# Placement of the token-major key copies in the VectorE schedule of the gated delta-net mixer (M1)

A Trainium2 kernel in raw Bass, reviewed for correctness before it was run.

## The reference

~~~python
import math
import jax
import jax.numpy as jnp
from jax import lax
import numpy as np
D_MODEL = 1024
BATCH = 1
SEQ = 256
DEPTH = 2
F32 = jnp.float32
DN_ALPHA = (2.0 * DEPTH) ** 0.25
DN_BETA = (8.0 * DEPTH) ** -0.25
LN_EPS = 1e-5
A_WIDTH = D_MODEL // 2
A_HEADS = 4
A_VDIM = A_WIDTH // A_HEADS
A_QKDIM = A_VDIM // 2
A_COLS = 3 * A_WIDTH
A_QBLOCK = 128
A_NORM_EPS = 1e-5
B_WIDTH = D_MODEL // 2
B_HEAD = 64
B_HEADS = B_WIDTH // B_HEAD
B_LORA_W = 64
B_LORA_A = 64
B_LORA_G = 128
B_COLS = 3 * B_WIDTH + B_LORA_W + B_LORA_A + B_LORA_G
B_SPLITS = (B_WIDTH, 2 * B_WIDTH, 3 * B_WIDTH, 3 * B_WIDTH + B_LORA_W, 3 * B_WIDTH + B_LORA_W + B_LORA_A)
B_LNX_EPS = 64e-5
C_DK = 128
C_DV = 128
C_KHEADS = D_MODEL // 128
C_VHEADS = 2 * C_KHEADS
C_QK_W = C_KHEADS * C_DK
C_V_W = C_VHEADS * C_DV
C_QKV_W = 2 * C_QK_W + C_V_W
C_COLS = C_QKV_W + C_V_W + 2 * C_VHEADS
C_SPLITS = (C_QKV_W, C_QKV_W + C_V_W, C_QKV_W + C_V_W + C_VHEADS)
C_CONV = 4
C_CHUNK = 64
C_NORM_EPS = 1e-6
N_EXPERTS = 64
TOP_K = 8
N_GROUPS = 8
TOPK_GROUPS = 4
D_EXPERT = D_MODEL // 4
ROUTE_SCALE = 2.5
MOE_BLOCK = 128
kernel_name = 'hybrid_diffattn_rwkv7_gdn_moe'
def layer_norm(x, g, b):
    xf = x.astype(F32)
    mu = jnp.mean(xf, -1, keepdims=True)
    var = jnp.mean(jnp.square(xf - mu), -1, keepdims=True)
    return ((xf - mu) * lax.rsqrt(var + LN_EPS) * g + b).astype(x.dtype)
def rms_norm(x, g, eps):
    xf = x.astype(F32)
    return xf * lax.rsqrt(jnp.mean(jnp.square(xf), -1, keepdims=True) + eps) * g
def l2_normalize(x, eps=1e-6):
    xf = x.astype(F32)
    return xf * lax.rsqrt(jnp.sum(jnp.square(xf), -1, keepdims=True) + eps)
def token_shift(p):
    return jnp.pad(p, ((0, 0), (1, 0), (0, 0)))[:, :-1]
def alibi_slopes(n):
    return jnp.asarray(np.array([2.0 ** (-8.0 * (i + 1) / n) for i in range(n)], dtype=np.float32))
def swiglu(h, wg, wu, wd):
    return (jax.nn.silu(h @ wg) * (h @ wu)) @ wd
def causal_depthwise_conv(x, w):
    kw, ch = w.shape
    return lax.conv_general_dilated(x, w[:, None, :].astype(x.dtype), window_strides=(1,), padding=[(kw - 1, 0)], dimension_numbers=('NWC', 'WIO', 'NWC'), feature_group_count=ch)
def blocked_diff_softmax(q, k, v, lam, slopes):
    bn, s = q.shape[0], q.shape[1]
    nb = s // A_QBLOCK
    scale = A_QKDIM ** -0.5
    pos_k = jnp.arange(s)
    qb = jnp.moveaxis(q.reshape(bn, nb, A_QBLOCK, A_HEADS, 2, A_QKDIM), 1, 0)
    def one_block(args):
        q_blk, i = args
        pos_q = i * A_QBLOCK + jnp.arange(A_QBLOCK)
        dist = (pos_q[:, None] - pos_k[None, :]).astype(F32)
        sc = jnp.einsum('bqhcd,bkhcd->bhcqk', q_blk, k).astype(F32) * scale
        sc = sc - slopes[None, :, None, None, None] * dist
        sc = jnp.where(dist >= 0, sc, -jnp.inf)
        p = jax.nn.softmax(sc, axis=-1)
        attn = p[:, :, 0] - lam * p[:, :, 1]
        return jnp.einsum('bhqk,bkhd->bqhd', attn.astype(v.dtype), v)
    out = lax.map(one_block, (qb, jnp.arange(nb)))
    return jnp.moveaxis(out, 0, 1).reshape(bn, s, A_HEADS, A_VDIM)
def diff_attention_group(pa, lam_params, norm_g, layer_idx):
    bn, s, _ = pa.shape
    q, k, v = jnp.split(pa, 3, axis=-1)
    q = q.reshape(bn, s, A_HEADS, 2, A_QKDIM)
    k = k.reshape(bn, s, A_HEADS, 2, A_QKDIM)
    v = v.reshape(bn, s, A_HEADS, A_VDIM)
    lam_init = 0.8 - 0.6 * math.exp(-0.3 * layer_idx)
    lp = lam_params.astype(F32)
    lam = jnp.exp(jnp.sum(lp[0] * lp[1])) - jnp.exp(jnp.sum(lp[2] * lp[3])) + lam_init
    o = blocked_diff_softmax(q, k, v, lam, alibi_slopes(A_HEADS))
    o = rms_norm(o, norm_g, A_NORM_EPS) * (1.0 - lam_init)
    return o.reshape(bn, s, A_WIDTH).astype(pa.dtype)
def rwkv7_scan(r, w_log, k, v, kk, a):
    bn, s, h, n = r.shape
    decay = jnp.exp(-jnp.exp(w_log.astype(F32)))
    xs = tuple(jnp.moveaxis(t.astype(F32), 1, 0) for t in (r, decay, k, v, kk, a))
    def step(state, inp):
        r_t, d_t, k_t, v_t, kk_t, a_t = inp
        sa = jnp.einsum('bhvk,bhk->bhv', state, -kk_t)
        state = state * d_t[:, :, None, :] + sa[..., None] * (kk_t * a_t)[:, :, None, :] + v_t[..., None] * k_t[:, :, None, :]
        return state, jnp.einsum('bhvk,bhk->bhv', state, r_t)
    _, ys = lax.scan(step, jnp.zeros((bn, h, n, n), F32), xs)
    return jnp.moveaxis(ys, 0, 1)
def rwkv7_group(pb, mix, w0, w2, a0, a2, g2, k_k, k_a, r_k, lnx_g, lnx_b):
    bn, s, _ = pb.shape
    pb = pb + (token_shift(pb) - pb) * mix
    r, k, v, xw, xa, xg = jnp.split(pb, B_SPLITS, axis=-1)
    w_log = -jax.nn.softplus(-(w0 + jnp.tanh(xw) @ w2)) - 0.5
    a = jax.nn.sigmoid(a0 + xa @ a2)
    g = jax.nn.sigmoid(xg) @ g2
    def hd(t):
        return t.reshape(bn, s, B_HEADS, B_HEAD)
    def hp(t):
        return t.reshape(B_HEADS, B_HEAD)
    r, k, v, w_log, a = hd(r), hd(k), hd(v), hd(w_log), hd(a)
    kk = l2_normalize(k * hp(k_k))
    k = k * (1.0 + (a - 1.0) * hp(k_a))
    y = rwkv7_scan(r, w_log, k, v, kk, a)
    mu = jnp.mean(y, -1, keepdims=True)
    var = jnp.mean(jnp.square(y - mu), -1, keepdims=True)
    y = (y - mu) * lax.rsqrt(var + B_LNX_EPS) * hp(lnx_g) + hp(lnx_b)
    y = y + jnp.sum(r * k * hp(r_k), -1, keepdims=True) * v
    return (y.reshape(bn, s, B_WIDTH) * g).astype(pb.dtype)
def attn_rwkv_mixer(x, w_in, a_lambda, a_norm_g, b_mix, b_w0, b_w2, b_a0, b_a2, b_g2, b_k_k, b_k_a, b_r_k, b_lnx_g, b_lnx_b, w_out, layer_idx):
    p = x @ w_in
    ya = diff_attention_group(p[..., :A_COLS], a_lambda, a_norm_g, layer_idx)
    yb = rwkv7_group(p[..., A_COLS:], b_mix, b_w0, b_w2, b_a0, b_a2, b_g2, b_k_k, b_k_a, b_r_k, b_lnx_g, b_lnx_b)
    return jnp.concatenate([ya, yb], axis=-1) @ w_out
def chunk_gated_delta_rule(q, k, v, g, beta):
    bn, s, h, dk = q.shape
    dv = v.shape[-1]
    n = s // C_CHUNK
    def chunks(t):
        return jnp.swapaxes(t.astype(F32).reshape((bn, n, C_CHUNK, h) + t.shape[3:]), 2, 3)
    q, k, v, g, beta = chunks(q), chunks(k), chunks(v), chunks(g), chunks(beta)
    g = jnp.cumsum(g, axis=-1)
    tri = jnp.tril(jnp.ones((C_CHUNK, C_CHUNK), bool))
    strict = jnp.tril(jnp.ones((C_CHUNK, C_CHUNK), bool), -1)
    decay = jnp.exp(jnp.where(tri, g[..., :, None] - g[..., None, :], -jnp.inf))
    kb = k * beta[..., None]
    lower = jnp.where(strict, jnp.einsum('bnhid,bnhjd->bnhij', kb, k) * decay, 0.0)
    rhs = jnp.concatenate([v * beta[..., None], kb * jnp.exp(g)[..., None]], axis=-1)
    sol = lax.linalg.triangular_solve(jnp.eye(C_CHUNK, dtype=F32) + lower, rhs, left_side=True, lower=True, unit_diagonal=True)
    u, w = sol[..., :dv], sol[..., dv:]
    attn = jnp.where(tri, jnp.einsum('bnhid,bnhjd->bnhij', q, k) * decay, 0.0)
    q_dec = q * jnp.exp(g)[..., None]
    k_dec = k * jnp.exp(g[..., -1:] - g)[..., None]
    g_last = jnp.exp(g[..., -1])
    def step(state, inp):
        u_c, w_c, q_c, k_c, a_c, gl = inp
        v_new = u_c - jnp.einsum('bhcd,bhde->bhce', w_c, state)
        o = jnp.einsum('bhcd,bhde->bhce', q_c, state) + jnp.einsum('bhij,bhje->bhie', a_c, v_new)
        state = state * gl[..., None, None] + jnp.einsum('bhcd,bhce->bhde', k_c, v_new)
        return state, o
    xs = tuple(jnp.moveaxis(t, 1, 0) for t in (u, w, q_dec, k_dec, attn, g_last))
    _, o = lax.scan(step, jnp.zeros((bn, h, dk, dv), F32), xs)
    return o.transpose(1, 0, 3, 2, 4).reshape(bn, s, h, dv)
def gated_deltanet_mixer(x, w_in, conv_w, a_log, dt_bias, norm_g, w_out):
    bn, s, _ = x.shape
    p = x @ w_in
    qkv, z, b, a = jnp.split(p, C_SPLITS, axis=-1)
    qkv = jax.nn.silu(causal_depthwise_conv(qkv, conv_w))
    q, k, v = jnp.split(qkv, (C_QK_W, 2 * C_QK_W), axis=-1)
    rep = C_VHEADS // C_KHEADS
    q = jnp.repeat(l2_normalize(q.reshape(bn, s, C_KHEADS, C_DK)) * (C_DK ** -0.5), rep, axis=2)
    k = jnp.repeat(l2_normalize(k.reshape(bn, s, C_KHEADS, C_DK)), rep, axis=2)
    v = v.reshape(bn, s, C_VHEADS, C_DV)
    beta = jax.nn.sigmoid(b.astype(F32))
    g = -jnp.exp(a_log.astype(F32)) * jax.nn.softplus(a.astype(F32) + dt_bias)
    o = chunk_gated_delta_rule(q, k, v, g, beta)
    o = rms_norm(o, norm_g, C_NORM_EPS) * jax.nn.silu(z.reshape(bn, s, C_VHEADS, C_DV).astype(F32))
    return o.reshape(bn, s, C_V_W).astype(x.dtype) @ w_out
def moe_ffn(x, router_w, router_b, exp_gate, exp_up, exp_down, sh_gate, sh_up, sh_down):
    bn, s, d = x.shape
    t = bn * s
    h = x.reshape(t, d)
    scores = jax.nn.sigmoid((h @ router_w).astype(F32))
    choice = scores + router_b
    per_group = N_EXPERTS // N_GROUPS
    grp_score = jnp.sum(lax.top_k(choice.reshape(t, N_GROUPS, per_group), 2)[0], axis=-1)
    _, gidx = lax.top_k(grp_score, TOPK_GROUPS)
    gmask = jnp.any(gidx[..., None] == jnp.arange(N_GROUPS), axis=1)
    choice = jnp.where(jnp.repeat(gmask, per_group, axis=1), choice, -jnp.inf)
    _, eidx = lax.top_k(choice, TOP_K)
    gate = jnp.take_along_axis(scores, eidx, axis=1)
    gate = gate / jnp.sum(gate, -1, keepdims=True) * ROUTE_SCALE
    tk = t * TOP_K
    flat_e = eidx.reshape(tk)
    flat_tok = jnp.repeat(jnp.arange(t, dtype=jnp.int32), TOP_K)
    flat_g = gate.reshape(tk)
    order = jnp.argsort(flat_e)
    e_sorted = flat_e[order]
    counts = jnp.bincount(flat_e, length=N_EXPERTS)
    start = jnp.cumsum(counts) - counts
    padded = (counts + MOE_BLOCK - 1) // MOE_BLOCK * MOE_BLOCK
    pend = jnp.cumsum(padded)
    pstart = pend - padded
    dest = pstart[e_sorted] + jnp.arange(tk, dtype=jnp.int32) - start[e_sorted]
    n_blocks = (tk + N_EXPERTS * (MOE_BLOCK - 1) + MOE_BLOCK - 1) // MOE_BLOCK
    npad = n_blocks * MOE_BLOCK
    slot_tok = jnp.full((npad,), t, jnp.int32).at[dest].set(flat_tok[order])
    slot_gate = jnp.zeros((npad,), F32).at[dest].set(flat_g[order])
    block_e = jnp.minimum(jnp.searchsorted(pend, jnp.arange(n_blocks) * MOE_BLOCK, side='right'), N_EXPERTS - 1)
    h_pad = jnp.concatenate([h, jnp.zeros((1, d), h.dtype)], axis=0)
    def expert_block(args):
        tok, e = args
        return swiglu(h_pad[tok], exp_gate[e], exp_up[e], exp_down[e])
    yb = lax.map(expert_block, (slot_tok.reshape(n_blocks, MOE_BLOCK), block_e)).reshape(npad, d)
    routed = jnp.zeros((t + 1, d), F32).at[slot_tok].add(yb.astype(F32) * slot_gate[:, None])[:t]
    shared = swiglu(h, sh_gate, sh_up, sh_down)
    return (routed.astype(x.dtype) + shared).reshape(bn, s, d)
def setup_inputs(seed: int = 0) -> dict:
    key = jax.random.key(seed)
    ks = iter(jax.random.split(key, 96))
    def nrm(shape, scale):
        return jax.random.normal(next(ks), shape, F32) * scale
    def unif(shape, lo, hi):
        return jax.random.uniform(next(ks), shape, F32, lo, hi)
    def gain(n):
        return 1.0 + nrm((n,), 0.02)
    def bias(n):
        return nrm((n,), 0.02)
    def moe_params(pfx):
        out = {}
        out[pfx + 'router_w'] = nrm((D_MODEL, N_EXPERTS), D_MODEL ** -0.5)
        out[pfx + 'router_b'] = nrm((N_EXPERTS,), 0.01)
        out[pfx + 'exp_gate'] = nrm((N_EXPERTS, D_MODEL, D_EXPERT), D_MODEL ** -0.5)
        out[pfx + 'exp_up'] = nrm((N_EXPERTS, D_MODEL, D_EXPERT), D_MODEL ** -0.5)
        out[pfx + 'exp_down'] = nrm((N_EXPERTS, D_EXPERT, D_MODEL), DN_BETA * D_EXPERT ** -0.5)
        out[pfx + 'sh_gate'] = nrm((D_MODEL, D_EXPERT), D_MODEL ** -0.5)
        out[pfx + 'sh_up'] = nrm((D_MODEL, D_EXPERT), D_MODEL ** -0.5)
        out[pfx + 'sh_down'] = nrm((D_EXPERT, D_MODEL), DN_BETA * D_EXPERT ** -0.5)
        return out
    inp = {}
    inp['x'] = nrm((BATCH, SEQ, D_MODEL), 1.0)
    inp['l0_w_in'] = nrm((D_MODEL, A_COLS + B_COLS), D_MODEL ** -0.5)
    inp['l0_a_lambda'] = nrm((4, A_QKDIM), 0.1)
    inp['l0_a_norm_g'] = gain(A_VDIM)
    inp['l0_b_mix'] = unif((B_COLS,), 0.0, 1.0)
    inp['l0_b_w0'] = unif((B_WIDTH,), -2.0, 1.0)
    inp['l0_b_w2'] = nrm((B_LORA_W, B_WIDTH), B_LORA_W ** -0.5)
    inp['l0_b_a0'] = unif((B_WIDTH,), -0.5, 0.5)
    inp['l0_b_a2'] = nrm((B_LORA_A, B_WIDTH), B_LORA_A ** -0.5)
    inp['l0_b_g2'] = nrm((B_LORA_G, B_WIDTH), B_LORA_G ** -0.5)
    inp['l0_b_k_k'] = 0.85 + nrm((B_WIDTH,), 0.05)
    inp['l0_b_k_a'] = 1.0 + nrm((B_WIDTH,), 0.05)
    inp['l0_b_r_k'] = nrm((B_WIDTH,), 0.1)
    inp['l0_b_lnx_g'] = gain(B_WIDTH)
    inp['l0_b_lnx_b'] = bias(B_WIDTH)
    inp['l0_w_out'] = nrm((A_WIDTH + B_WIDTH, D_MODEL), DN_BETA * (A_WIDTH + B_WIDTH) ** -0.5)
    inp['l0_ln1_g'] = gain(D_MODEL)
    inp['l0_ln1_b'] = bias(D_MODEL)
    inp.update(moe_params('l0_'))
    inp['l0_ln2_g'] = gain(D_MODEL)
    inp['l0_ln2_b'] = bias(D_MODEL)
    inp['l1_w_in'] = nrm((D_MODEL, C_COLS), D_MODEL ** -0.5)
    inp['l1_conv_w'] = nrm((C_CONV, C_QKV_W), C_CONV ** -0.5)
    inp['l1_a_log'] = jnp.log(unif((C_VHEADS,), 1.0, 16.0))
    dt = jnp.exp(unif((C_VHEADS,), math.log(1e-3), math.log(1e-1)))
    inp['l1_dt_bias'] = dt + jnp.log(-jnp.expm1(-dt))
    inp['l1_norm_g'] = gain(C_DV)
    inp['l1_w_out'] = nrm((C_V_W, D_MODEL), DN_BETA * C_V_W ** -0.5)
    inp['l1_ln1_g'] = gain(D_MODEL)
    inp['l1_ln1_b'] = bias(D_MODEL)
    inp.update(moe_params('l1_'))
    inp['l1_ln2_g'] = gain(D_MODEL)
    inp['l1_ln2_b'] = bias(D_MODEL)
    return inp
def reference(x, l0_w_in, l0_a_lambda, l0_a_norm_g, l0_b_mix, l0_b_w0, l0_b_w2, l0_b_a0, l0_b_a2, l0_b_g2, l0_b_k_k, l0_b_k_a, l0_b_r_k, l0_b_lnx_g, l0_b_lnx_b, l0_w_out, l0_ln1_g, l0_ln1_b, l0_router_w, l0_router_b, l0_exp_gate, l0_exp_up, l0_exp_down, l0_sh_gate, l0_sh_up, l0_sh_down, l0_ln2_g, l0_ln2_b, l1_w_in, l1_conv_w, l1_a_log, l1_dt_bias, l1_norm_g, l1_w_out, l1_ln1_g, l1_ln1_b, l1_router_w, l1_router_b, l1_exp_gate, l1_exp_up, l1_exp_down, l1_sh_gate, l1_sh_up, l1_sh_down, l1_ln2_g, l1_ln2_b):
    mix_params = (
        (l0_w_in, l0_a_lambda, l0_a_norm_g, l0_b_mix, l0_b_w0, l0_b_w2, l0_b_a0, l0_b_a2, l0_b_g2, l0_b_k_k, l0_b_k_a, l0_b_r_k, l0_b_lnx_g, l0_b_lnx_b, l0_w_out),
        (l1_w_in, l1_conv_w, l1_a_log, l1_dt_bias, l1_norm_g, l1_w_out),
    )
    norm_params = ((l0_ln1_g, l0_ln1_b, l0_ln2_g, l0_ln2_b), (l1_ln1_g, l1_ln1_b, l1_ln2_g, l1_ln2_b))
    moe_params = (
        (l0_router_w, l0_router_b, l0_exp_gate, l0_exp_up, l0_exp_down, l0_sh_gate, l0_sh_up, l0_sh_down),
        (l1_router_w, l1_router_b, l1_exp_gate, l1_exp_up, l1_exp_down, l1_sh_gate, l1_sh_up, l1_sh_down),
    )
    for layer in range(DEPTH):
        if layer % 2 == 0:
            m = attn_rwkv_mixer(x, *mix_params[layer], layer_idx=layer)
        else:
            m = gated_deltanet_mixer(x, *mix_params[layer])
        ln1_g, ln1_b, ln2_g, ln2_b = norm_params[layer]
        x = layer_norm(DN_ALPHA * x + m, ln1_g, ln1_b)
        x = layer_norm(DN_ALPHA * x + moe_ffn(x, *moe_params[layer]), ln2_g, ln2_b)
    return x
_drawn_inputs = setup_inputs
def setup_inputs(seed=0):
    import zlib
    import numpy as np
    out = dict(_drawn_inputs(seed))
    spreads = {}
    factors = {'l1_norm_g': 3.621, 'l1_ln2_g': 3.01, 'l1_ln2_b': 2.844}
    for name, (base, spread) in spreads.items():
        noise = np.random.default_rng([zlib.crc32(name.encode()), seed]).standard_normal(out[name].shape)
        drawn = base * np.exp(spread * noise) if base else spread * noise
        out[name] = jnp.asarray(drawn.astype(out[name].dtype))
    for name, factor in factors.items():
        out[name] = (out[name] * factor).astype(out[name].dtype)
    return out
~~~

## The kernel before

This version deadlocked:

~~~text
DeadlockException: Deadlock detected!
simulate(): machine quiescent with 36 timeline(s) still parked — deadlock:
  core 0 I-355: parked on SemWait { wait: SyncWait { sync_type: semaphore, id: 142, ant_name: Some("uw_out"), wait_mode: sem_ge_imm, wait_value: Some(4), wait_reg: None }, receive_overhead_ns: 0 }
  core 0 I-3880: parked on DeviceAcquire { device: Engine { engine: PE, component: WAIT_STAGE }, role: OTHER, parts: DeviceParts { mask: 65535, mode: 0 } }
  core 0 I-3880: parked on SemWait { wait: SyncWait { sync_type: semaphore, id: 160, ant_name: Some("k_tm_ready"), wait_mode: sem_ge_imm, wait_value: Some(2), wait_reg: None }, receive_overhead_ns: 29 }
  core 0 I-3881: parked on DeviceAcquire { device: Engine { engine: PE, component: WAIT_STAGE }, role: OTHER, parts: DeviceParts { mask: 65535, mode: 0 } }
  core 0 I-3882: parked on DeviceAcquire { device: Engine { engine: PE, component: WAIT_STAGE }, role: OTHER, parts: DeviceParts { mask: 65535, mode: 0 } }
  core 0 I-3883: parked on DeviceAcquire { device: Engine { engine: PE, component: WAIT_STAGE }, role: OTHER, parts: DeviceParts { mask: 65535, mode: 0 } }
  core 0 I-3884: parked on DeviceAcquire { device: Engine { engine: PE, component: WAIT_STAGE }, role: OTHER, parts: DeviceParts { mask: 65535, mode: 0 } }
  core 0 I-3885: parked on DeviceAcquire { device: Engine { engine: PE, component: WAIT_STAGE }, role: OTHER, parts: DeviceParts { mask: 65535, mode: 0 } }
[cut]
~~~

Parts that the change does not touch are left out, as marked.

~~~python
import math
from contextlib import ExitStack, contextmanager
import numpy as np
import concourse.bass as bass
from concourse import mybir
F32 = mybir.dt.float32
F32R = mybir.dt.float32r
I32 = mybir.dt.int32
ALU = mybir.AluOpType
ACT = mybir.ActivationFunctionType
AX = mybir.AxisListType.X
P = 128
SEQ, D = 256, 1024
TT = SEQ // P
KT = D // P
ALPHA = 4.0 ** 0.25
LN_EPS = 1e-5
NE, NG, GE, TOPG = 64, 8, 8, 4
DE = D // 4
SLOTS = 64
ROUNDS = SEQ // SLOTS
ROUTE_SCALE = 2.5
EPI = 4
ITERS = NE // EPI
O_ITERS = (ROUNDS - 1) * ITERS
PCOLS = ROUNDS * NE + EPI
FAR = 1e30
RING = 4
WIDE = 4096
NARROW = 2048
CH = WIDE // KT
C_ID, C_STRICT, C_INCL, C_ONES, C_TRIU = 0, 128, 256, 384, 512
C_LVL = 640
LEVELS = 6
C_HALF = C_LVL + LEVELS * P
C_SEG = C_HALF + P
C_LOW = C_SEG + P
C_IOTA = C_LOW + P
C_G8 = C_IOTA + SLOTS
C_HEAD = C_G8 + NG * NG
C_END = C_HEAD + 32
SLOPES = [2.0 ** (-8.0 * (i + 1) / 4) for i in range(4)]
MIX_ARENA = 20016
XL1_AT = 14336
XL0_AT, XL0B_AT = 7184, 18448
N_M = {"M0": 9, "M1": 16}
# ... lines 47 to 70 left out
OVER = ["onehot_ready", "gated_ready", "gathered", "gathered_lo", "gathered_hi", "gate_up_done", "silu_ready", "act_ready", "gates_turned", "gates_out",
        "pair_turned", "turned_ready", "down_done", "y_lo", "y_hi", "pair_combined", "wide_used", "narrow_used"
        ] + [f"{ring}_loaded{n}" for ring in ("wide", "narrow") for n in range(RING)]
class Sems(dict):
# ... lines 75 to 77 left out
    def __missing__(self, name):
        self[name] = self.ctx.enter_context(self.nc.semaphore(name))
# ... lines 80 to 82 left out
def build_program(nc, a, out, stages=("M0", "E0", "M1", "E1")):
    with ExitStack() as ctx:
        S = Sems(nc, ctx)
        def sb(name, shape, dt=F32):
            return ctx.enter_context(nc.sbuf_tensor(name, shape, dt))
# ... lines 88 to 94 left out
        def rounded(name, *dims, dt=F32R):
            return under[-1].enter_context(nc.sbuf_tensor(name, [P, *dims], dt))
# ... lines 97 to 124 left out
        ps = ctx.enter_context(nc.psum_tensor("ps", [P, 8, 512], F32))
# ... lines 126 to 183 left out
        ROOT = {name: n + 1 for n, name in enumerate(x for st in stages for x in roots.get(st, []) + ["ln_" + st])}
# ... lines 185 to 196 left out
        UNITS = {"M0": 13, "M1": 24}
# ... lines 198 to 245 left out
        KR = area(8208, 4, 2, SEQ)
# ... lines 247 to 277 left out
        N = [area(1024 * i, 4, SEQ, base=nflat) for i in range(8)]
        X, XT_, T1, QT = (area(2048 * i, 16, P, base=nflat) for i in range(4))
        w12 = wide[:, 1:3, :].rearrange("p a b -> p (a b)")
        G_ = area(0, TT, 512, base=w12)
        BV = area(1024, TT, 512, base=w12)
        U_ = area(2048, TT, 512, base=w12)
        Yr = area(3072, TT, 8, 64, base=w12)
        XKT = area(4096, TT, 4, P, base=w12)
        Sbd = area(5120, 4, P, base=w12)
        Ytmp = area(5632, TT, 8, 64, base=w12)
        EM = math.exp(-0.5)
        STEP = {name: n + 1 for names in (
# ... lines 290 to 336 left out
        def solve_pe(pe, s):
            mm = nc.tensor.matmul
            X, XT, T1 = X_of(s)
            Q = QT_of(s)
# ... lines 341 to 372 left out
        def solve_dve(dve, v, s):
            X, XT, T1 = X_of(s)
            Q = QT_of(s)
# ... lines 376 to 556 left out
        def m0_act(act):
            A_ = nc.scalar.activation
# ... lines 559 to 619 left out
        def m0_dve(dve, v, link):
# ... lines 621 to 785 left out
            Y = Yr.rearrange("p t h c -> p (t h) c")
# ... lines 787 to 810 left out
        yT16 = area(0, 16, SEQ)
        k_tm = area(4096, TT, KH, P)
        v_tm = area(6144, TT, VH, P)
        z_tm = area(10240, TT, VH, P)
# ... lines 815 to 844 left out
        GSTEP = {name: n + 1 for n, name in enumerate(("craw_zero", "gates_ready", "kd_ready", "vnew_zero"))}
# ... lines 846 to 857 left out
        def m1_params(pool):
# ... lines 859 to 873 left out
            for r in range(2):
# ... lines 875 to 878 left out
                for b in range(4):
                    TTg(Dr[:, 4 * b:4 * b + 4, :], spread(cm(C_SEG), 1, [P, 4, P]),
                        spread(gg[:, r, 4 * b:4 * b + 4], 2, [P, 4, P]), ALU.mult).then_inc(S["seg_ready"], 1)
                kk = spread(k_tm[:, r], 2, [P, KH, 2, P])
                pool.wait_ge(S["k_tm_ready"], 4)
                TTg(kbg.rearrange("p (h r) c -> p h r c", r=2), kk,
                    spread(bg[:, r, :].rearrange("p (h r) -> p h r", r=2), 3, [P, KH, 2, P]), ALU.mult).then_inc(S["kbg_ready"], 1)
# ... lines 886 to 891 left out
        def m1_pe(pe):
# ... lines 893 to 895 left out
            for u in range(M1_UNITS):
# ... lines 897 to 935 left out
                if u in (18, 20):
                    b = (u - 18) // 2
                    pe.wait_ge(S["qk_normed"], 3 + b)
                    if b:
                        pe.wait_ge(S["k_tm_ready"], 2)
                    for tt in range(TT):
                        for t in range(4):
                            last = tr(ps[:, 6 + tt, t * P:(t + 1) * P], qkF[:, 8 + 4 * b + t, tt * P:(tt + 1) * P], ident)
                        last.then_inc(S["k_turned"], 1)
            for r in range(2):
                tok = slice(r * P, (r + 1) * P)
# ... lines 947 to 954 left out
                if r == 0:
                    pe.wait_ge(S["k_tm_ready"], 4)
                    pe.wait_ge(S["v_out"], 8)
                else:
# ... lines 959 to 972 left out
                        last = tr(ps[:, 4 + b, t * P:(t + 1) * P], at1[:, 4 * b + t, :], ident)
                    last.then_inc(S["at_turned"], 1)
                pe.wait_ge(S["aT_out"], 4 * r + 4)
                solve_pe(pe, SOLVE1 + r)
                pe.wait_ge(S["XT_ready"], 24 * (SOLVE1 + r) + 24)
                pe.wait_ge(S["vb_ready"], r + 1)
                pe.wait_ge(S["kbg_ready"], r + 1)
                for b in range(4):
                    for t in range(4):
                        last = mm(ps[:, b, t * P:(t + 1) * P], XT1[:, 4 * b + t, :], vb[:, 4 * b + t, :], start=True, stop=True)
                    last.then_inc(S["u1_done"], 1)
                for b in range(4):
                    for t in range(4):
                        last = mm(ps[:, 4 + b, t * P:(t + 1) * P], kbg[:, 4 * b + t, :], XT1[:, 4 * b + t, :], start=True, stop=True)
                    last.then_inc(S["w1_done"], 1)
                pe.wait_ge(S["uw_out"], 2 * r + 2)
                pe.wait_ge(S["kdec_ready"], r + 1)
                for hf in range(2):
                    c = 2 * r + hf
                    r0 = 64 * hf
                    rows = slice(r0, r0 + 64)
                    for b in range(4):
                        pe.wait_ge(S["state_ready"], B4 + 4 * c + b + 1)
                        for t in range(4):
                            last = mm(ps[rows, b, t * P:(t + 1) * P], wT[:, 4 * b + t, rows], St[:, 4 * b + t, :], start=True, stop=True)
                        last.then_inc(S["wS_done"], 1)
                        if hf:
                            pe.wait_ge(S["o_out"], 4 * (c - 1) + b + 1)
                        for t in range(2):
                            last = mm(ps[rows, 4 + b, t * 2 * P:(t + 1) * 2 * P], qkF[:, 2 * b + t, c * 64:(c + 1) * 64],
                                      St[:, 4 * b + 2 * t:4 * b + 2 * t + 2, :].rearrange("p u c -> p (u c)"), start=True, stop=True)
                        last.then_inc(S["qS_done"], 1)
                    for b in range(4):
                        pe.wait_ge(S["vnew_ready"], 4 * c + b + 1)
                        for t in range(4):
                            last = mm(ps[:, b, t * P:(t + 1) * P], kdec[rows, 4 * b + t, :], vnew[rows, 4 * b + t, :], start=True, stop=True)
                        last.then_inc(S["incr_done"], 1)
                    for b in range(4):
                        pe.wait_ge(S["qS_read"], 4 * c + b + 1)
                        for t in range(4):
                            last = mm(ps[rows, 4 + b, t * P:(t + 1) * P], aT_[:, 4 * b + t, rows], vnew[:, 4 * b + t, :], start=True, stop=True)
                        last.then_inc(S["av_done"], 1)
            for i in range(8):
                tt, q = divmod(i, 4)
                pe.wait_ge(S["gdn_out"], tt + 1)
                if i == 0:
                    pe.wait_ge(S["state_ready"], B4 + 20)
                o2 = v_tm[:, tt].rearrange("p h c -> p (h c)")
                for k in range(4):
                    last = tr(ps[:, i, k * P:(k + 1) * P], o2[:, 4 * q + k::16], ident)
                last.then_inc(S["outs_turned"], 1)
            pe.wait_ge(S["outsT_ready"], B4 + 8)
            for j in range(4):
                n = base + 12 + j
                pe.wait_ge(*w_load(n))
                w4 = wide[:, n % RING, :].rearrange("p (k c) -> p k c", k=4)
                for tt in range(TT):
                    for h in range(2):
                        for k in range(4):
                            last = mm(ps[:, 2 * tt + h, :], yT16[:, 4 * j + k, tt * P:(tt + 1) * P], w4[:, k, h * 512:(h + 1) * 512],
                                      start=(j == 0 and k == 0), stop=(j == 3 and k == 3))
                last.then_inc(S["wide_used"], 1)
        def m1_act(act):
            A_ = nc.scalar.activation
            def gates():
                act.wait_ge(S["ba_done"], 1)
                ba = ps[:, 5, 0:64].rearrange("p (t c) -> p t c", t=TT)
                A_(beta, ba[:, :, 0:VH], ACT.Exp, scale=-1.0).then_inc(S["beta_exp"], 1)
                A_(alog, alog, ACT.Exp).then_inc(S["beta_exp"], 1)
                act.wait_ge(S["abs_ready"], 1)
                A_(ab, ab, ACT.Exp, scale=-1.0).then_inc(S["abs_exp"], 1)
                act.wait_ge(S["abs_ready"], 2)
                A_(ab, ab, ACT.Ln).then_inc(S["abs_exp"], 1)
            def silu_unit(u):
                act.wait_ge(S["conv_done"], u + 1)
                dst = qkF[:, 2 * u:2 * u + 2, :] if u < 8 else cacc[:, u % 2]
                A_(dst, cacc[:, u % 2], ACT.Silu).then_inc(S["conv_act"], 1)
            def v_unit(u):
                act.wait_ge(S["v_turned"], u - 7)
                nc.scalar.copy(v_tm[:, :, 2 * (u - 8):2 * (u - 8) + 2, :],
                               ps[:, 4 + u % 2, :].rearrange("p (a b c) -> p a b c", a=TT, b=2)).then_inc(S["v_out"], 1)
            for u in range(M1_UNITS):
                if u == 4:
                    gates()
                act.wait_ge(S["unit_done"], U0 + u + 1)
                if u + 2 < M1_UNITS:
                    split_high(act, "M1", u + 2)
                if u == 20:
                    act.wait_ge(S["qk_normed"], 4)
                if u < 16:
                    if u >= 2:
                        act.wait_ge(S["conv_done"], u - 1)
                    else:
                        act.wait_ge(S["gdn_step"], GSTEP["craw_zero"])
                    nc.scalar.copy(craw[:, u % 2, :, 3:SEQ + 3], ps[:, u % 4, :].rearrange("p (t c) -> p t c", t=2)
                                   ).then_inc(S["unit_out"], 1)
                else:
                    A_(z_tm[:, :, 2 * (u - 16):2 * (u - 16) + 2, :], ps[:, u % 4, :].rearrange("p (a b c) -> p a b c", a=TT, b=2),
                       ACT.Silu).then_inc(S["unit_out"], 1)
                if 1 <= u <= 16:
                    silu_unit(u - 1)
                if 10 <= u <= 17:
                    v_unit(u - 2)
                if u == 6:
                    act.wait_ge(S["gsums_done"], 1)
                    A_(eg, ps[:, 7, 0:2 * VH].rearrange("p (t h) -> p t h", t=TT), ACT.Exp).then_inc(S["gsums_out"], 1)
                    A_(glb, ps[:, 7, 4 * VH:8 * VH].rearrange("p (t h) -> p t h", t=4), ACT.Exp).then_inc(S["gsums_out"], 1)
                    act.wait_ge(S["gdn_step"], GSTEP["kd_ready"])
                    A_(kd, kd, ACT.Exp).then_inc(S["kd_exp"], 1)
                if 12 <= u < 16:
                    b = u - 12
                    inv_root(act, norms(b), f"qk{b}")
            for r in range(2):
                for b in range(4):
                    act.wait_ge(S["dsum_done"], 4 * r + b + 1)
                    A_(Ed[:, 4 * b:4 * b + 4, :], ps[:, b, :].rearrange("p (u c) -> p u c", u=4), ACT.Exp).then_inc(S["seg_exp"], 1)
                for b in range(4):
                    act.wait_ge(S["at_turned"], 4 * r + b + 1)
                    if r:
                        act.wait_ge(S["av_done"], 8)
                    nc.scalar.copy(aT_[:, 4 * b:4 * b + 4, :], ps[:, 4 + b, :].rearrange("p (u c) -> p u c", u=4)).then_inc(S["aT_out"], 1)
                solve_act(act, SOLVE1 + r)
                act.wait_ge(S["w1_done"], 4 * r + 4)
                nc.scalar.copy(wT, ps[:, 4:8, :].rearrange("p b (u c) -> p (b u) c", u=4)).then_inc(S["uw_out"], 1)
                inv_root(act, o_ms[:, r, :], f"gdn{r}")
            for i in (0, 2, 4, 6):
                tt, q = divmod(i, 4)
                act.wait_ge(S["outs_turned"], B4 + i + 1)
                nc.scalar.copy(yT16[:, 4 * q:4 * q + 4, tt * P:(tt + 1) * P], ps[:, i, :].rearrange("p (k t) -> p k t", k=4)
                               ).then_inc(S["outsT_ready"], 1)
        def m1_dve(dve, v, link):
            ts_, tt_, stt = v.tensor_scalar, v.tensor_tensor, v.scalar_tensor_tensor
            v.memset(craw[:, :, :, 0:3], 0.0).then_inc(S["gdn_step"], 1)
            def gates():
                dve.wait_ge(S["ba_done"], 1)
                dve.wait_ge(S["beta_exp"], 2)
                link(tt_(xa, ps[:, 5, 0:64].rearrange("p (t c) -> p t c", t=TT)[:, :, VH:2 * VH], spread(dtb, 1, [P, TT, VH]), ALU.add))
                link(ts_(ab, xa, -1.0, None, ALU.mult))
                tt_(ab, ab, xa, ALU.max).then_inc(S["abs_ready"], 1)
                dve.wait_ge(S["abs_exp"], 1)
                ts_(ab, ab, 1.0, None, ALU.add).then_inc(S["abs_ready"], 1)
                link(ts_(beta, beta, 1.0, None, ALU.add))
                link(v.reciprocal(beta, beta))
                dve.wait_ge(S["abs_exp"], 2)
                link(stt(out=gg, in0=xa, scalar=0.0, in1=ab, op0=ALU.max, op1=ALU.add))
                stt(out=gg, in0=gg, scalar=-1.0, in1=spread(alog, 1, [P, TT, VH]), op0=ALU.mult, op1=ALU.mult).then_inc(S["gdn_step"], 1)
            def conv(u):
                dve.wait_ge(S["unit_out"], U0 + u + 1)
                if 2 <= u < 10:
                    dve.wait_ge(S["conv_act"], u - 1)
                elif u >= 10:
                    dve.wait_ge(S["v_turned"], u - 9)
                for j in range(4):
                    for t in range(2):
                        w = ccols[:, 2 * u + t, j:j + 1]
                        src = craw[:, u % 2, t, j:j + SEQ]
                        dst = cacc[:, u % 2, t, :]
                        if j == 0:
                            last = ts_(dst, src, w, None, ALU.mult)
                        else:
                            last = stt(out=dst, in0=src, scalar=w, in1=dst, op0=ALU.mult, op1=ALU.add)
                        if (j, t) != (3, 1):
                            link(last)
                last.then_inc(S["conv_done"], 1)
            for u in range(22):
                if u % 2:
                    split_low(dve, v, "M1", u + 2)
                if u == 0:
                    dve.wait_ge(S["mixer_in"], P0 + M1_IN)
                if u == 4:
                    gates()
                if u < 16:
                    conv(u)
                if u == 6:
                    dve.wait_ge(S["gsums_done"], 1)
                    dve.wait_ge(S["gsums_out"], 2)
                    link(v.tensor_copy(gcs, ps[:, 7, 0:2 * VH].rearrange("p (t h) -> p t h", t=TT)))
                    tt_(kd, ps[:, 7, 2 * VH:4 * VH].rearrange("p (t h) -> p t h", t=TT), gcs, ALU.subtract).then_inc(S["gdn_step"], 1)
                    link(tt_(bg, beta, eg, ALU.mult))
                    dve.wait_ge(S["gdn_step"], GSTEP["kd_ready"])
                    v.engine_nop().then_inc(S["gsums_out"], 1)
                if 9 <= u < 13:
                    b = u - 9
                    dve.wait_ge(S["conv_act"], 2 * b + 2)
                    if b >= 2:
                        dve.wait_ge(S["ss_done"], b - 1)
                    q4 = qkF[:, 4 * b:4 * b + 4, :]
                    tt_(squares(b), q4, q4, ALU.mult).then_inc(S["sq_ready"], 1)
                if 12 < u < 17:
                    b = u - 13
                    dve.wait_ge(S["root_ready"], 2 * ROOT[f"qk{b}"])
                    q4 = qkF[:, 4 * b:4 * b + 4, :]
                    tt_(q4, q4, norms(b), ALU.mult).then_inc(S["qk_normed"], 1)
                if 11 <= u < 15:
                    b = u - 11
                    dve.wait_ge(S["ss_done"], b + 1)
                    if b >= 2:
                        dve.wait_ge(S["qk_normed"], b - 1)
                    ts_(norms(b), ps[:, 6:8, :].rearrange("p b (t c) -> p (b t) c", t=2), 1e-6, float(P) if b < 2 else 1.0,
                        ALU.add, ALU.mult).then_inc(S["square_ready"], 1)
            for b in range(2):
                for tt in range(TT):
                    dve.wait_ge(S["k_turned"], 2 * b + tt + 1)
                    v.tensor_copy(k_tm[:, tt, 4 * b:4 * b + 4, :], ps[:, 6 + tt, :].rearrange("p (t c) -> p t c", t=4)
                                  ).then_inc(S["k_tm_ready"], 1)
            dve.wait_ge(S["qk_normed"], 4)
            dve.wait_ge(S["v_turned"], 8)
            dve.wait_ge(S["unit_out"], U0 + M1_UNITS)
            v.memset(St, 0.0).then_inc(S["state_ready"], 1)
            for _ in range(3):
                dve.wait_ge(S["state_ready"], B4 + 1)
                v.engine_nop().then_inc(S["state_ready"], 1)
            v.memset(vnew, 0.0).then_inc(S["gdn_step"], 1)
            dve.wait_ge(S["gdn_step"], GSTEP["vnew_zero"])
            for r in range(2):
                for b in range(4):
                    blk = slice(4 * b, 4 * b + 4)
                    dve.wait_ge(S["seg_exp"], 4 * r + b + 1)
                    link(tt_(Ed[:, blk, :], Ed[:, blk, :], spread(cm(C_LOW), 1, [P, 4, P]), ALU.mult))
                dve.wait_ge(S["kkqk_done"], 2 * r + 2)
                for b in range(4):
                    blk = slice(4 * b, 4 * b + 4)
                    e4 = Ed[:, blk, :].rearrange("p (h r) c -> p h r c", r=2)
                    def pair(bank):
                        return spread(ps[:, bank + b // 2, (b % 2) * 2 * P:(b % 2 + 1) * 2 * P].rearrange("p (h c) -> p h c", h=2), 2, [P, 2, 2, P])
                    link(tt_(A1[:, blk, :].rearrange("p (h r) c -> p h r c", r=2), e4, pair(4), ALU.mult))
                    tt_(A1[:, blk, :], A1[:, blk, :], spread(beta[:, r, blk], 2, [P, 4, P]), ALU.mult).then_inc(S["A_ready"], 1)
                    tt_(at1[:, blk, :].rearrange("p (h r) c -> p h r c", r=2), e4, pair(6), ALU.mult).then_inc(S["at_ready"], 1)
                for b in range(4):
                    dve.wait_ge(S["A_turned"], 4 * r + b + 1)
                    last = v.tensor_copy(AT1[:, 4 * b:4 * b + 4, :], ps[:, b, :].rearrange("p (u c) -> p u c", u=4))
                    if b < 3:
                        link(last)
                last.then_inc(S["AT_ready"], 1)
                tt_(vb, v_tm[:, r], spread(beta[:, r, :], 2, [P, VH, P]), ALU.mult).then_inc(S["vb_ready"], 1)
                dve.wait_ge(S["A_turned"], 4 * r + 4)
                dve.wait_ge(S["at_turned"], 4 * r + 4)
                solve_dve(dve, v, SOLVE1 + r)
                dve.wait_ge(S["u1_done"], 4 * r + 4)
                v.tensor_copy(u_, ps[:, 0:4, :].rearrange("p b (u c) -> p (b u) c", u=4)).then_inc(S["uw_out"], 1)
                dve.wait_ge(S["uw_out"], 2 * r + 2)
                for hf in range(2):
                    c = 2 * r + hf
                    rows = slice(64 * hf, 64 * hf + 64)
                    def bank(n):
                        return ps[rows, n, :].rearrange("p (u c) -> p u c", u=4)
                    for b in range(4):
                        blk = slice(4 * b, 4 * b + 4)
                        dve.wait_ge(S["wS_done"], 4 * c + b + 1)
                        tt_(vnew[rows, blk, :], u_[rows, blk, :], bank(b), ALU.subtract).then_inc(S["vnew_ready"], 1)
                    for b in range(4):
                        blk = slice(4 * b, 4 * b + 4)
                        dve.wait_ge(S["qS_done"], 4 * c + b + 1)
                        tt_(v_tm[rows, r, blk, :], bank(4 + b), spread(eg[rows, r, blk], 2, [64, 4, P]), ALU.mult).then_inc(S["qS_read"], 1)
                        link(tt_(St[:, blk, :], St[:, blk, :], spread(glb[:, c, blk], 2, [P, 4, P]), ALU.mult))
                        dve.wait_ge(S["incr_done"], B3 + 4 * c + b + 1)
                        tt_(St[:, blk, :], St[:, blk, :], ps[:, b, :].rearrange("p (u c) -> p u c", u=4), ALU.add).then_inc(S["state_ready"], 1)
                    for b in range(4):
                        blk = slice(4 * b, 4 * b + 4)
                        dve.wait_ge(S["qS_read"], 4 * c + b + 1)
                        dve.wait_ge(S["av_done"], 4 * c + b + 1)
                        tt_(v_tm[rows, r, blk, :], v_tm[rows, r, blk, :], bank(4 + b), ALU.add).then_inc(S["o_out"], 1)
                    dve.wait_ge(S["state_ready"], B4 + 4 * c + 8)
                dve.wait_ge(S["o_out"], 8 * r + 8)
                o = v_tm[:, r]
                scratch = Ed if r == 0 else St
                link(tt_(scratch, o, o, ALU.mult))
                link(v.tensor_reduce(o_ms[:, r, :], scratch, AX, ALU.add))
                ts_(o_ms[:, r, :], o_ms[:, r, :], 1.0 / P, 1e-6, ALU.mult, ALU.add).then_inc(S["square_ready"], 1)
                link(tt_(o, o, spread(ong, 1, [P, VH, P]), ALU.mult))
                link(tt_(o, o, z_tm[:, r], ALU.mult))
                dve.wait_ge(S["root_ready"], 2 * ROOT[f"gdn{r}"])
                tt_(o, o, spread(o_ms[:, r, :], 2, [P, VH, P]), ALU.mult).then_inc(S["gdn_out"], 1)
            for i in (1, 3, 5, 7):
                tt, q = divmod(i, 4)
                dve.wait_ge(S["outs_turned"], B4 + i + 1)
                v.tensor_copy(yT16[:, 4 * q:4 * q + 4, tt * P:(tt + 1) * P], ps[:, i, :].rearrange("p (k t) -> p k t", k=4)
                              ).then_inc(S["outsT_ready"], 1)
            dve.wait_ge(S["wide_used"], RING + wide_at["M1"] + 16)
        mixer_loads, mixer_params, mixer_pe, mixer_act, mixer_dve = {}, {}, {}, {}, {}
        mixer_loads["M0"], mixer_params["M0"], mixer_pe["M0"], mixer_act["M0"], mixer_dve["M0"] = m0_loads, m0_params, m0_pe, m0_act, m0_dve
        mixer_loads["M1"], mixer_params["M1"], mixer_pe["M1"], mixer_act["M1"], mixer_dve["M1"] = m1_loads, m1_params, m1_pe, m1_act, m1_dve
        for name in OVER:
            S["over_" + name]
        block = ctx.enter_context(nc.Block())
        @block.sync
        def _(sp):
            sp.dma_start(x_tok[:, :, :], a["x"][0].rearrange("(t p) d -> p t d", p=P)).then_inc(S["x_in"], 16)
            sp.dma_start(cst[:, :], a["constants"]).then_inc(S["const_in"], 16)
            def wide_chunk(n, src):
                sp.wait_ge(S["wide_used"], n + 1)
                nk, w = src.shape[1:]
                dst = wide[:, n % RING, 0:nk * w].rearrange("p (k c) -> p k c", k=nk)
                for k0, k1 in ((0, nk // 4), (nk // 4, nk // 2), (nk // 2, nk)):
                    sp.dma_start(dst[:, k0:k1, :], src[:, k0:k1, :]).then_inc(w_load(n)[0], 16)
            def gate_up(slot, used, value, sem, g, u):
                sp.wait_ge(used, value)
                dst = wide[:, slot, :].rearrange("p (h n) -> p h n", h=2)
                sp.dma_start(dst[:, 0, :], g).then_inc(sem, 16)
                sp.dma_start(dst[:, 1, 0:NARROW // 2], u[:, 0:NARROW // 2]).then_inc(sem, 16)
                sp.dma_start(dst[:, 1, NARROW // 2:], u[:, NARROW // 2:]).then_inc(sem, 16)
            def down(slot, used, value, sem, d):
                sp.wait_ge(used, value)
                sp.dma_start(narrow[:, slot, :], d).then_inc(sem, 16)
            def moe_loads(st):
                pfx = f"l{st[1]}_"
                n, m = wide_at[st], narrow_at[st]
                sg = a[pfx + "sh_gate"].rearrange("(p k) f -> p (k f)", k=KT)
                su = a[pfx + "sh_up"].rearrange("(p k) f -> p (k f)", k=KT)
                sd = a[pfx + "sh_down"].rearrange("(p k) f -> p (k f)", k=2)
                gate_up(n % RING, S["wide_used"], n + 1, w_load(n)[0], sg, su)
                down(m % RING, S["narrow_used"], m + 1, n_load(m)[0], sd)
                eg = a[pfx + "exp_gate"].rearrange("e (p k) f -> p e (k f)", k=KT)
                eu = a[pfx + "exp_up"].rearrange("e (p k) f -> p e (k f)", k=KT)
                ed = a[pfx + "exp_down"].rearrange("e (p k) f -> p e (k f)", k=2)
                n, m = n + 1, m + 1
                with sp.Fori(0, ITERS) as it:
                    for j in range(EPI):
                        gate_up((n + j) % RING, S["wide_used"], it * EPI + (n + j + 1), w_load(n + j)[0],
                                eg[:, bass.ds(it * EPI + j, 1), :].rearrange("p e n -> p (e n)"),
                                eu[:, bass.ds(it * EPI + j, 1), :].rearrange("p e n -> p (e n)"))
                    for j in range(EPI):
                        down((m + j) % RING, S["narrow_used"], it * EPI + (m + j + 1), n_load(m + j)[0],
                             ed[:, bass.ds(it * EPI + j, 1), :].rearrange("p e n -> p (e n)"))
                k = moe_no[st]
                sp.wait_ge(S["flag_ready"], k + 1)
                many = sp.value_load(flag[0:1, 0:1])
                with sp.If(many > SLOTS):
                    sp.wait_ge(S["pair_combined"], 2 * ITERS * (k + 1))
                    o = "over_"
                    with sp.Fori(0, ROUNDS - 1) as r:
                        with sp.Fori(0, ITERS) as it:
                            for j in range(EPI):
                                gate_up(j, S[o + "wide_used"], r * (ITERS * EPI) + it * EPI + (j + 1), S[f"{o}wide_loaded{j}"],
                                        eg[:, bass.ds(it * EPI + j, 1), :].rearrange("p e n -> p (e n)"),
                                        eu[:, bass.ds(it * EPI + j, 1), :].rearrange("p e n -> p (e n)"))
                            for j in range(EPI):
                                down(j, S[o + "narrow_used"], r * (ITERS * EPI) + it * EPI + (j + 1), S[f"{o}narrow_loaded{j}"],
                                     ed[:, bass.ds(it * EPI + j, 1), :].rearrange("p e n -> p (e n)"))
                    sp.wait_ge(S[o + "pair_combined"], 2 * O_ITERS)
                    sp.wait_ge(S["ln_done"], stages.index(st) + 1)
                    for name in sorted(S):
                        if name.startswith(o):
                            sp.sem_clear(S[name])
            for st in stages:
                if st[0] == "M":
                    mixer_loads[st](sp, wide_chunk)
                else:
                    moe_loads(st)
            sp.wait_ge(S["ln_done"], len(stages))
            sp.dma_start(out[0].rearrange("(t p) d -> p t d", p=P), x_tok[:, :, :]).then_inc(S["stored"], 16)
            sp.wait_ge(S["stored"], 16)
        @block.gpsimd
        def _(pool):
            for i, st in enumerate(stages):
                pfx = f"l{st[1]}_"
                if st[0] == "M":
                    mixer_params[st](pool)
                else:
                    if i:
                        pool.wait_ge(S["ln_done"], i)
                    pool.dma_start(router_w, a[pfx + "router_w"].rearrange("(p k) e -> p k e", k=KT)).then_inc(S["router_in"], 16)
                    pool.dma_start(rb, a[pfx + "router_b"].partition_broadcast(P)).then_inc(S["router_in"], 16)
                if i:
                    pool.wait_ge(S["ln_done"], i)
                ln = pfx + ("ln1_" if st[0] == "M" else "ln2_")
                pool.dma_start(lng[:, :], a[ln + "g"].partition_broadcast(P)).then_inc(S["ln_in"], 16)
                pool.dma_start(lnb[:, :], a[ln + "b"].partition_broadcast(P)).then_inc(S["ln_in"], 16)
        @block.tensor
        def _(pe):
            mm = nc.tensor.matmul
            def turn_x(i):
                if i == 0:
                    pe.wait_ge(S["const_in"], 16)
                    pe.wait_ge(S["x_in"], 16)
                else:
                    pe.wait_ge(S["ln_done"], i)
                for b in range(4):
                    tt, half = divmod(b, 2)
                    for k in range(4):
                        kt = 4 * half + k
                        last = nc.tensor.transpose(ps[:, 4 + b, k * P:(k + 1) * P], x_tok[:, tt, kt::KT], ident)
                    last.then_inc(S["x_turned"], 1)
            def gather(o):
                for kt in range(KT):
                    c = (kt % 2) * EPI * SLOTS
                    for tt in range(TT):
                        for part in range(2):
                            last = mm(ps[:, 4 + kt // 2, c:c + EPI * SLOTS], h_parts[:, tt, part, kt, :],
                                      oh[:, tt].rearrange("p e s -> p (e s)"),
                                      start=(tt == 0 and part == 0), stop=(tt == 1 and part == 1))
                    if kt % 2:
                        last.then_inc(S[o + "gathered"], 1)
            def expert_loop(o, iters, base, wide0, narrow0, k):
                q = S
                with pe.Fori(0, iters) as it:
                    pe.wait_ge(q[o + "onehot_ready"], it + (base + k + 1))
                    gather(o)
                    for p in range(2):
                        for e in range(2):
                            n = wide0 + 2 * p + e
                            pe.wait_ge(q[f"{o}wide_loaded{n % RING}"], it * 48 + 48 * (n // RING + 1))
                        for kt in range(KT):
                            if p == 0 and kt % 2 == 0:
                                pe.wait_ge(q[o + ("gathered_lo" if kt < 4 else "gathered_hi")], it * 2 + (2 * base + kt % 4 // 2 + 1))
# ... lines 1378 to 1688 left out
def kernel(**inputs):
# ... lines 1690 to 1695 left out
    for name, value in arrays.items():
        value = np.ascontiguousarray(value)
        dram[f"in_{name}"] = value
        a[name] = nc.dram_tensor(f"in_{name}", value.shape, mybir.dt.from_np(value.dtype), kind="ExternalInput").ap()
    out = nc.dram_tensor("out_dram", (1, SEQ, D), F32, kind="ExternalOutput").ap()
# ... lines 1701 to 1703 left out
~~~

## The change

TensorE turns the normalised keys to token-major form in two groups during projection units 18 and 20, through PSUM banks 6 and 7. VectorE drains each group into `k_tm`. The change moves the drains from after VectorE's unit loop into trips 19 and 21, one trip behind each group of transposes. The two banks are then free for the second group while the projection units go on.

~~~diff
--- before.py
+++ after.py
@@ -1169,13 +1169,14 @@
                     if b >= 2:
                         dve.wait_ge(S["qk_normed"], b - 1)
                     ts_(norms(b), ps[:, 6:8, :].rearrange("p b (t c) -> p (b t) c", t=2), 1e-6, float(P) if b < 2 else 1.0,
                         ALU.add, ALU.mult).then_inc(S["square_ready"], 1)
-            for b in range(2):
-                for tt in range(TT):
-                    dve.wait_ge(S["k_turned"], 2 * b + tt + 1)
-                    v.tensor_copy(k_tm[:, tt, 4 * b:4 * b + 4, :], ps[:, 6 + tt, :].rearrange("p (t c) -> p t c", t=4)
-                                  ).then_inc(S["k_tm_ready"], 1)
+                if u in (19, 21):
+                    b = (u - 19) // 2
+                    for tt in range(TT):
+                        dve.wait_ge(S["k_turned"], 2 * b + tt + 1)
+                        v.tensor_copy(k_tm[:, tt, 4 * b:4 * b + 4, :], ps[:, 6 + tt, :].rearrange("p (t c) -> p t c", t=4)
+                                      ).then_inc(S["k_tm_ready"], 1)
             dve.wait_ge(S["qk_normed"], 4)
             dve.wait_ge(S["v_turned"], 8)
             dve.wait_ge(S["unit_out"], U0 + M1_UNITS)
             v.memset(St, 0.0).then_inc(S["state_ready"], 1)
~~~

## The check

The check is the build for the chip, then a run in the instruction-level simulator with its race detector on. The run must end, and the outputs must be finite and agree with the reference within bounds. The ways it can end:

A. it passes
B. a data race: two accesses to the same memory (SBUF, PSUM or DRAM) that nothing orders, a PSUM bank conflict among them
C. a semaphore race: a wait that different increments can meet, or an increment or clear that is not ordered with a wait and can change what the wait sees
D. deadlock or hang: instructions wait on each other for ever, whether the build finds the cycle, the simulator stops, or the run times out
E. NaN or inf turns up in an output or on the way
F. wrong values: finite, but they differ from the reference by more than the check allows
G. a read of memory that was never written or still holds another tile's data, or an access out of bounds
H. the build refuses the kernel: no space, an operand or instruction that the hardware rules do not allow, or a check of the builder such as low-precision accumulation
I. the chip stops the program with an error

## The review, before the run

**The old cycle.** TensorE at `u == 20` waits `pe.wait_ge(S["k_tm_ready"], 2)`. VectorE raised that semaphore only after `for u in range(22)`. Trip 21 opens with `split_low(dve, v, "M1", u + 2)`, that is unit 23. ScalarE calls `split_high` for unit u+2 after `unit_done` of unit u, so the split buffers look two deep. The low split of unit 23 must then wait for unit 21, which TensorE had not reached. This fits the parked `k_tm_ready >= 2`.

**The new order, trip by trip.**
- TensorE u=18 waits `qk_normed` 3. VectorE gives that in trip 15 (`12 < u < 17`, b = u-13). It writes banks 6 and 7, and `k_turned` becomes 2.
- VectorE u=19 splits unit 21, which needs unit 19 at most. It then waits `k_turned` 1 and 2, both raised before TensorE starts unit 19. `k_tm_ready` becomes 2.
- TensorE u=20 needs `qk_normed` 4 (VectorE trip 16) and `k_tm_ready` 2. Both exist. `k_turned` becomes 4.
- VectorE u=21 splits unit 23 after unit 21, which TensorE can now reach. It copies on `k_turned` 3 and 4, and `k_tm_ready` becomes 4.
- No wait in trips 19 or 21 depends on a later VectorE trip.

**ScalarE and the loader.** ScalarE's wait for `qk_normed` 4 at u=20 was already met in trip 16. The parked `uw_out >= 4` cannot belong to an engine still needed for units 21 to 23. It appears to be the SP queue holding the output-weight load, though that code is not shown.

**Banks 6 and 7.**
- The last square-sum read is `ts_(norms(b), ps[:, 6:8, :]...)` in trip 14. It precedes `qk_normed` 3, which TensorE waits for before its first key transpose.
- The second group waits for both copies of the first.
- The r=0 products wait `k_tm_ready` 4, and `v_out` 8 covers banks 4 and 5.
- The Trainium skill's page on PSUM says two engines must be kept apart by bank and quadrant. Here every handover is by whole bank; bank 7 is being written while bank 6 is read, which is legal.

**Semaphores.** `k_turned` is raised only by TensorE, four times. `k_tm_ready` is raised only by VectorE, four times. The values 1 to 4 match `2 * b + tt + 1`, and no wait can be met by another engine's increment.

**The `k_tm` area (4096 to 6144).** The first copies now run earlier, so a former user of that space could be exposed.
- `v_tm`, `z_tm` and `yT16` are disjoint from it: 6144 to 10240, 10240 to 14336 and 0 to 4096.
- Square sums finish with `ss_done` 4 in trip 14.
- `cacc` is last read by the value transposes. Those appear to precede u=18 on TensorE, since ScalarE's last `v_unit` is at u=17.
- The old position did not wait for units 22 and 23 either, so the space cannot be a live split buffer.
- Readers on Pool wait `k_tm_ready` 4.

**Indices.** `8 + 4 * b + t` matches `k_tm[:, tt, 4 * b:4 * b + 4, :]`. `(19, 21)` gives b = 0, 1, and both trips lie inside `range(22)`.

**Downstream, not reached by the deadlocked run.**
- `state_ready` counts 4 + 16 = 20, which matches `B4 + 20`.
- `gdn_step` reaches 4 as named.
- `uw_out` is 2 per r.
- `aT_` is protected at r=1 by `av_done` 8.
- `Ed` as scratch at r=0 is read out before `square_ready`. ScalarE waits for that in `inv_root` before it refills `Ed`.
- `vnew` is zeroed before a 128-row contraction reads it.
- `yT16` is written only after the transposes that follow every scan read.

**Numerics.** The arithmetic is unchanged.

**Least trust.** The hidden `split_low` and the hidden areas for `squares`, `craw` and `cacc` deserve it. An overlap with `k_tm`, or a wait deeper than two units, would be the way to fail. The visible order argues against both.

Chances: A 72%, B 9%, C 3%, D 8%, E 1%, F 4%, G 2%, H 1%, I 0%.

Forecast: A

## The result

The version passed the check.

## Why

**The old deadlock.** On TensorE, the trip `u == 20` block first waits `pe.wait_ge(S["qk_normed"], 3 + b)`, which is 4, and then `pe.wait_ge(S["k_tm_ready"], 2)`, where the log shows it parked. Trips 21 to 23 follow. On VectorE, `split_low(dve, v, "M1", u + 2)` at the head of trip 21 comes first, and the copies came after the loop.

The printed code shows where VectorE stood. TensorE had passed `qk_normed` 4, so VectorE had done its multiply in trip 16. The last printed waits of its unit loop are also in trip 16. The first two copies would not have blocked, because `k_turned` reached 2 in TensorE's trip 18. So VectorE was held inside one of the `split_low` calls of trips 17, 19 and 21.

The passing run excludes trips 17 and 19. Up to those calls the code is unchanged, and TensorE still cannot pass `k_tm_ready` 2 until the copies in trip 19 have run. The call in trip 21 remains. VectorE waited there for progress that lay behind TensorE's wait, and TensorE waited for copies that lay behind that call. What the call waits for is left out; a split buffer freed by unit 21 fits.

**The new order.** In trip 19 VectorE waits for `k_turned` 1 and 2. TensorE raises both in trip 18, which needs only `qk_normed` 3 in the printed block. VectorE gives that in trip 15, where b = 2. The copies that bring `k_tm_ready` to 2 stand ahead of trip 21 in VectorE's program, so TensorE can go on. Trip 21 drains the second group on `k_turned` 3 and 4.

**Banks 6 and 7.** VectorE's last read of the square sums, `ts_(norms(b), ps[:, 6:8, :]...`, is in trip 14, ahead of the multiply of trip 15 that raises `qk_normed` to 3. The second group is written only after `k_tm_ready` 2, and the products of r = 0 wait for 4.

**Keys and counts.** The first group reads `qkF` 8 to 11, which the multiply of b = 2 finishes. The second reads 12 to 15, finished by b = 3. Both semaphores end at 4, and b takes 0 and 1 in `if u in (19, 21):`.

**Slips that would break it (not run).**
- Both groups in trip 21 behind its `split_low` would rebuild the cycle.
- The first group ahead of the multiply in trip 15 would make VectorE wait for transposes that need that multiply.
- Without `pe.wait_ge(S["k_tm_ready"], 2)`, the second transposes could overwrite banks 6 and 7 while VectorE still reads them.
- `range(21)` would leave out the second drain, and the waits for `k_tm_ready` 4 would never be met.

**Later code.** In the deadlocked run TensorE and VectorE stopped before their loops over r. The passing run reached and finished them with values inside the bounds.

**Not settled.** The evidence does not name the engine behind the parked `uw_out` 4, nor the former users of `k_tm`'s space. It gives no timing.

## On a chip

No chip run is shown. The Trainium skill's page on PSUM says the chip neither stalls nor arbitrates when two engines meet in one bank and quadrant. The printed semaphores order the hand-over of banks 6 and 7 between the key transposes and the copies without relying on timing, but the hand-overs in the lines left out rest on the simulator pass alone.

## The review in hindsight

The review was right. The step that decided it is the trip-by-trip trace, above all "both raised before TensorE starts unit 19" together with "No wait in trips 19 or 21 depends on a later VectorE trip." For the printed waits, that settles the order on which the old version failed.

It left the old cycle as an inference from buffers that "look two deep". The printed lines allow more. TensorE's `qk_normed` 4 wait stands ahead of its `k_tm_ready` 2 wait, so VectorE must already have been past trip 16, where only the `split_low` calls could hold it. Which of the three calls it was needed the passing run.

One argument is weak: "The old position did not wait for units 22 and 23 either, so the space cannot be a live split buffer." The old copies never ran, since the log still shows `k_tm_ready` 2 unmet and the first two would not have blocked. Their position proves nothing about the memory layout. The conclusion held, but the support for it is the later pass under the race detector.

## What to carry to other kernels

When one engine waits for a drain on another, check that no call ahead of the drain in the second engine's program needs work that comes after the wait in the first engine's program. A drain placed after a software-pipelined loop stands behind every look-ahead call of that loop. When moving it inward, recount at least these: the trip that raises its input, the trip that needs its output, the last earlier reader of the PSUM banks it uses, and the last earlier user of the space it writes. Take no evidence from the position of code that a deadlocked run never reached.
